# Splitting two late query-weight loads by partition and one cache-shift copy into uneven shares on the SP queue

A Trainium2 kernel in raw Bass, reviewed for correctness before it was run.

## The reference

~~~python
import jax, jax.numpy as jnp
from jax import lax
import numpy as np
D_MODEL = 1024
BATCH = 1
SEQ = 256
DEPTH = 2
DEC_BATCH = 8
DEC_SEQ = 4
PAST_LEN = 2048
PAGE_SIZE = 128
HEAD_DIM = 64
MIX_WIDTH = D_MODEL
A_GROUPS = ((128, 1), (512, 4), (2048, 16))
A_HEADS_PER_GROUP = 2
A_HEADS = A_HEADS_PER_GROUP * len(A_GROUPS)
A_WIDTH = A_HEADS * HEAD_DIM
B_WIDTH = (MIX_WIDTH - A_WIDTH) // 2
C_WIDTH = MIX_WIDTH - A_WIDTH - B_WIDTH
C_HEADS = C_WIDTH // HEAD_DIM
CONV_WIDTH = 3
CHUNK = 128
BAND_BLOCK = 128
N_BUCKETS = 32
REL_MAX_DIST = 2048
PEER_HEADS = 8
N_KEYS = 128
N_EXPERTS = N_KEYS * N_KEYS
D_KEY = 256
TOPK_HALF = 16
TOPK = 16
PEER_BLOCK = 256
EPS = 1e-6
NEG = -1e30
SCALE = HEAD_DIM ** -0.5
IN_COLS = 3 * A_WIDTH + 3 * B_WIDTH + 2 * C_WIDTH
IN_SPLITS = (A_WIDTH, 2 * A_WIDTH, 3 * A_WIDTH, 3 * A_WIDTH + B_WIDTH, 3 * A_WIDTH + 2 * B_WIDTH,
             3 * A_WIDTH + 3 * B_WIDTH, 3 * A_WIDTH + 3 * B_WIDTH + C_WIDTH)
kernel_name = 'hymba_dilated_conv_gmlp_peer_step'
def _rms(x, g):
    xf = x.astype(jnp.float32)
    y = xf * lax.rsqrt(jnp.mean(xf * xf, axis=-1, keepdims=True) + EPS)
    return (y * g.astype(jnp.float32)).astype(x.dtype)
def _t5_bucket(dist):
    d = np.maximum(np.asarray(dist), 0)
    max_exact = N_BUCKETS // 2
    ratio = np.log(np.maximum(d, 1).astype(np.float32) / max_exact) / np.log(REL_MAX_DIST / max_exact)
    large = np.minimum(max_exact + (ratio * (N_BUCKETS - max_exact)).astype(np.int32), N_BUCKETS - 1)
    return np.where(d < max_exact, d, large).astype(np.int32)
def _mixer_front(xn, w_in, q_g, k_g, cv_g):
    shp = xn.shape[:-1]
    qa, ka, va, xb, gb, gc, cu, cv = jnp.split(xn @ w_in, IN_SPLITS, axis=-1)
    q = _rms(qa.reshape(*shp, A_HEADS, HEAD_DIM), q_g)
    k = _rms(ka.reshape(*shp, A_HEADS, HEAD_DIM), k_g)
    v = va.reshape(*shp, A_HEADS, HEAD_DIM)
    zb = gc * xb
    u = jax.nn.gelu(cu).reshape(*shp, C_HEADS, HEAD_DIM)
    vc = _rms(jax.nn.gelu(cv).reshape(*shp, C_HEADS, HEAD_DIM), cv_g)
    return q, k, v, zb, gb, u, vc
def _dilated_band_prompt(q, k, v, bias_tab, window, dil):
    b, s, h, dh = q.shape
    n_off = window // dil
    L = s // dil
    nb = -(-L // BAND_BLOCK)
    Lp = nb * BAND_BLOCK
    bp = b * dil
    def to_sub(t):
        t = t.reshape(b, L, dil, h, dh).transpose(0, 2, 1, 3, 4).reshape(bp, L, h, dh)
        return jnp.pad(t, ((0, 0), (0, Lp - L), (0, 0), (0, 0)))
    def two_blocks(t):
        prev = jnp.pad(t, ((0, 0), (BAND_BLOCK, 0), (0, 0), (0, 0)))[:, :Lp].reshape(bp, nb, BAND_BLOCK, h, dh)
        return jnp.concatenate([prev, t.reshape(bp, nb, BAND_BLOCK, h, dh)], axis=2)
    qb = to_sub(q).reshape(bp, nb, BAND_BLOCK, h, dh)
    kb = two_blocks(to_sub(k))
    vb = two_blocks(to_sub(v))
    qi = np.arange(BAND_BLOCK)[:, None]
    kj = np.arange(2 * BAND_BLOCK)[None, :]
    off = qi + BAND_BLOCK - kj
    band = (off >= 0) & (off <= n_off)
    mask = band[None] & ((np.arange(nb)[:, None, None] > 0) | (kj[None] >= BAND_BLOCK))
    bias = jnp.take(bias_tab, _t5_bucket(off * dil), axis=0).transpose(2, 0, 1).astype(jnp.float32)
    logits = jnp.einsum('bnqhd,bnkhd->bnhqk', qb, kb).astype(jnp.float32) * SCALE + bias
    logits = jnp.where(mask[None, :, None], logits, NEG)
    lse = jax.nn.logsumexp(logits, axis=-1)
    p = jnp.exp(logits - lse[..., None])
    o = jnp.einsum('bnhqk,bnkhd->bnqhd', p.astype(v.dtype), vb)
    o = o.reshape(b, dil, Lp, h, dh)[:, :, :L].transpose(0, 2, 1, 3, 4).reshape(b, s, h, dh)
    lse = lse.transpose(0, 1, 3, 2).reshape(b, dil, Lp, h)[:, :, :L].transpose(0, 2, 1, 3).reshape(b, s, h)
    return o, lse
def _dilated_gather_sample(q, kv_new, kv_buf, bias_tab, window, dil):
    t = q.shape[1]
    lb = kv_buf.shape[1]
    n_off = window // dil
    kv_all = jnp.concatenate([kv_buf, kv_new], axis=1)
    jj = np.arange(n_off + 1)
    idx = lb + np.arange(t)[:, None] - jj[None, :] * dil
    valid = idx >= 0
    g = kv_all[:, np.maximum(idx, 0)]
    bias = jnp.take(bias_tab, _t5_bucket(jj * dil), axis=0).T.astype(jnp.float32)
    logits = jnp.einsum('bthd,btkhd->bthk', q, g[:, :, :, 0]).astype(jnp.float32) * SCALE + bias[None, None]
    logits = jnp.where(valid[None, :, None, :], logits, NEG)
    lse = jax.nn.logsumexp(logits, axis=-1)
    p = jnp.exp(logits - lse[..., None])
    o = jnp.einsum('bthk,btkhd->bthd', p.astype(q.dtype), g[:, :, :, 1])
    return o, lse, kv_all[:, -lb:]
def _combine_groups(outs, lses):
    alpha = jax.nn.softmax(jnp.stack(lses, axis=0), axis=0)
    a = jnp.concatenate([o * alpha[i][..., None].astype(o.dtype) for i, o in enumerate(outs)], axis=-2)
    return a.reshape(*a.shape[:-2], A_WIDTH)
def _conv3(zz, w, t):
    y = w[0] * zz[:, :t]
    for j in range(1, CONV_WIDTH):
        y = y + w[j] * zz[:, j:j + t]
    return y
def _chunk_mlp_prompt(u, vc, ws, bs):
    b, s = u.shape[:2]
    wm = jnp.where(np.tril(np.ones((CHUNK, CHUNK), bool)), ws, 0)
    vr = vc.reshape(b, s // CHUNK, CHUNK, C_HEADS, HEAD_DIM)
    mix = jnp.einsum('hts,bnshd->bnthd', wm, vr) + bs.T[:, :, None]
    return u * mix.reshape(b, s, C_HEADS, HEAD_DIM)
def _chunk_mlp_sample(u, vc, ws, bs):
    t = u.shape[1]
    wm = jnp.where(np.tril(np.ones((t, t), bool)), ws[:, :t, :t], 0)
    return u * (jnp.einsum('hts,bshd->bthd', wm, vc) + bs[:, :t].T[:, :, None])
def _merge_out(ya, yb, yc, w_out):
    yc = yc.reshape(*yc.shape[:-2], C_WIDTH)
    return jnp.concatenate([ya, yb, yc], axis=-1) @ w_out
def _peer(xn, wq, k1, k2, eu, ev):
    shp = xn.shape
    xt = xn.reshape(-1, shp[-1])
    n = xt.shape[0]
    blk = min(PEER_BLOCK, n)
    nblk = -(-n // blk)
    xt = jnp.pad(xt, ((0, nblk * blk - n), (0, 0))).reshape(nblk, blk, shp[-1])
    def one_block(xb):
        q = (xb @ wq).reshape(blk, PEER_HEADS, 2, D_KEY // 2)
        s1 = jnp.einsum('nhd,kd->nhk', q[:, :, 0], k1).astype(jnp.float32)
        s2 = jnp.einsum('nhd,kd->nhk', q[:, :, 1], k2).astype(jnp.float32)
        t1, i1 = lax.top_k(s1, TOPK_HALF)
        t2, i2 = lax.top_k(s2, TOPK_HALF)
        cand = (t1[..., :, None] + t2[..., None, :]).reshape(blk, PEER_HEADS, TOPK_HALF * TOPK_HALF)
        ts, ti = lax.top_k(cand, TOPK)
        e = (jnp.take_along_axis(i1, ti // TOPK_HALF, axis=-1) * N_KEYS
             + jnp.take_along_axis(i2, ti % TOPK_HALF, axis=-1))
        g = jax.nn.softmax(ts, axis=-1)
        hid = jax.nn.gelu(jnp.einsum('nd,nhkd->nhk', xb, eu[e]))
        return jnp.einsum('nhk,nhkd->nd', (g * hid).astype(xb.dtype), ev[e])
    y = lax.map(one_block, xt)
    return y.reshape(nblk * blk, shp[-1])[:n].reshape(shp)
def _layer_prompt(x, rel_bias, lp):
    (g_mix, w_in, q_g, k_g, conv_w, cv_g, c_ws, c_bs, w_out, g_ffn, pq, pk1, pk2, pu, pv) = lp
    s = x.shape[1]
    q, k, v, zb, gb, u, vc = _mixer_front(_rms(x, g_mix), w_in, q_g, k_g, cv_g)
    outs, lses, kv_rows = [], [], []
    for i, (win, dil) in enumerate(A_GROUPS):
        sl = slice(i * A_HEADS_PER_GROUP, (i + 1) * A_HEADS_PER_GROUP)
        o, lse = _dilated_band_prompt(q[:, :, sl], k[:, :, sl], v[:, :, sl], rel_bias[:, sl], win, dil)
        outs.append(o)
        lses.append(lse)
        kv_rows.append(jnp.stack([k[:, :, sl], v[:, :, sl]], axis=2)[:, s - min(win, s):])
    ya = _combine_groups(outs, lses)
    zz = jnp.pad(zb, ((0, 0), (CONV_WIDTH - 1, 0), (0, 0)))
    yb = gb * _conv3(zz, conv_w, s)
    conv_rows = zz[:, -(CONV_WIDTH - 1):]
    yc = _chunk_mlp_prompt(u, vc, c_ws, c_bs)
    h = x + _merge_out(ya, yb, yc, w_out)
    y = h + _peer(_rms(h, g_ffn), pq, pk1, pk2, pu, pv)
    return y, kv_rows, conv_rows
def _layer_sample(x, kv_bufs, conv_buf, rel_bias, lp):
    (g_mix, w_in, q_g, k_g, conv_w, cv_g, c_ws, c_bs, w_out, g_ffn, pq, pk1, pk2, pu, pv) = lp
    t = x.shape[1]
    q, k, v, zb, gb, u, vc = _mixer_front(_rms(x, g_mix), w_in, q_g, k_g, cv_g)
    kv_new = jnp.stack([k, v], axis=2)
    outs, lses, new_bufs = [], [], []
    for i, (win, dil) in enumerate(A_GROUPS):
        sl = slice(i * A_HEADS_PER_GROUP, (i + 1) * A_HEADS_PER_GROUP)
        o, lse, nbuf = _dilated_gather_sample(q[:, :, sl], kv_new[:, :, :, sl], kv_bufs[i], rel_bias[:, sl], win, dil)
        outs.append(o)
        lses.append(lse)
        new_bufs.append(nbuf)
    ya = _combine_groups(outs, lses)
    zz = jnp.concatenate([conv_buf, zb], axis=1)
    yb = gb * _conv3(zz, conv_w, t)
    new_conv = zz[:, -(CONV_WIDTH - 1):]
    yc = _chunk_mlp_sample(u, vc, c_ws, c_bs)
    h = x + _merge_out(ya, yb, yc, w_out)
    y = h + _peer(_rms(h, g_ffn), pq, pk1, pk2, pu, pv)
    return y, new_bufs, new_conv, vc
def setup_inputs(seed: int = 0) -> dict:
    key = jax.random.key(seed)
    ks = jax.random.split(key, 24)
    f32 = jnp.float32
    def nrm(k, shape, scale):
        return jax.random.normal(k, shape, f32) * scale
    return {
        'x_prompt': nrm(ks[0], (BATCH, SEQ, D_MODEL), 1.0),
        'x_sample': nrm(ks[1], (DEC_BATCH, DEC_SEQ, D_MODEL), 1.0),
        'cache_a_kv_w128': nrm(ks[2], (DEPTH, DEC_BATCH, min(A_GROUPS[0][0], PAST_LEN), 2, A_HEADS_PER_GROUP, HEAD_DIM), 1.0),
        'cache_a_kv_w512': nrm(ks[3], (DEPTH, DEC_BATCH, min(A_GROUPS[1][0], PAST_LEN), 2, A_HEADS_PER_GROUP, HEAD_DIM), 1.0),
        'cache_a_kv_w2048': nrm(ks[4], (DEPTH, DEC_BATCH, min(A_GROUPS[2][0], PAST_LEN), 2, A_HEADS_PER_GROUP, HEAD_DIM), 1.0),
        'state_b_conv': nrm(ks[5], (DEPTH, DEC_BATCH, CONV_WIDTH - 1, B_WIDTH), 1.0),
        'rel_bias': nrm(ks[6], (N_BUCKETS, A_HEADS), 0.5),
        'norm_mix': 1.0 + nrm(ks[7], (DEPTH, D_MODEL), 0.05),
        'w_in': nrm(ks[8], (DEPTH, D_MODEL, IN_COLS), D_MODEL ** -0.5),
        'q_norm': 1.0 + nrm(ks[9], (DEPTH, HEAD_DIM), 0.05),
        'k_norm': 1.0 + nrm(ks[10], (DEPTH, HEAD_DIM), 0.05),
        'conv_w': nrm(ks[11], (DEPTH, CONV_WIDTH, B_WIDTH), CONV_WIDTH ** -0.5),
        'c_v_norm': 1.0 + nrm(ks[12], (DEPTH, C_HEADS, HEAD_DIM), 0.05),
        'c_ws': nrm(ks[13], (DEPTH, C_HEADS, CHUNK, CHUNK), CHUNK ** -0.5),
        'c_bs': 1.0 + nrm(ks[14], (DEPTH, C_HEADS, CHUNK), 0.1),
        'w_out': nrm(ks[15], (DEPTH, MIX_WIDTH, D_MODEL), MIX_WIDTH ** -0.5),
        'norm_ffn': 1.0 + nrm(ks[16], (DEPTH, D_MODEL), 0.05),
        'peer_wq': nrm(ks[17], (DEPTH, D_MODEL, PEER_HEADS * D_KEY), D_MODEL ** -0.5),
        'peer_k1': nrm(ks[18], (DEPTH, N_KEYS, D_KEY // 2), (D_KEY // 2) ** -0.5),
        'peer_k2': nrm(ks[19], (DEPTH, N_KEYS, D_KEY // 2), (D_KEY // 2) ** -0.5),
        'peer_u': nrm(ks[20], (DEPTH, N_EXPERTS, D_MODEL), D_MODEL ** -0.5),
        'peer_v': nrm(ks[21], (DEPTH, N_EXPERTS, D_MODEL), 0.25),
    }
def reference(x_prompt, x_sample, cache_a_kv_w128, cache_a_kv_w512, cache_a_kv_w2048, state_b_conv,
              rel_bias, norm_mix, w_in, q_norm, k_norm, conv_w, c_v_norm, c_ws, c_bs, w_out, norm_ffn,
              peer_wq, peer_k1, peer_k2, peer_u, peer_v):
    yp, ys = x_prompt, x_sample
    kvp = [[], [], []]
    kvs = [[], [], []]
    convp, convs, cvs = [], [], []
    for l in range(DEPTH):
        lp = (norm_mix[l], w_in[l], q_norm[l], k_norm[l], conv_w[l], c_v_norm[l], c_ws[l], c_bs[l],
              w_out[l], norm_ffn[l], peer_wq[l], peer_k1[l], peer_k2[l], peer_u[l], peer_v[l])
        yp, rows, crow = _layer_prompt(yp, rel_bias, lp)
        ys, bufs, cbuf, vrows = _layer_sample(
            ys, (cache_a_kv_w128[l], cache_a_kv_w512[l], cache_a_kv_w2048[l]), state_b_conv[l], rel_bias, lp)
        for i in range(len(A_GROUPS)):
            kvp[i].append(rows[i])
            kvs[i].append(bufs[i])
        convp.append(crow)
        convs.append(cbuf)
        cvs.append(vrows)
    return (yp, ys,
            jnp.stack(kvp[0]), jnp.stack(kvs[0]),
            jnp.stack(kvp[1]), jnp.stack(kvs[1]),
            jnp.stack(kvp[2]), jnp.stack(kvs[2]),
            jnp.stack(convp), jnp.stack(convs),
            jnp.stack(cvs))
_drawn_inputs = setup_inputs
def setup_inputs(seed=0):
    import zlib
    import numpy as np
    out = dict(_drawn_inputs(seed))
    spreads = {}
    factors = {'q_norm': 5.394}
    for name, (base, spread) in spreads.items():
        noise = np.random.default_rng([zlib.crc32(name.encode()), seed]).standard_normal(out[name].shape)
        drawn = base * np.exp(spread * noise) if base else spread * noise
        out[name] = __import__('jax').numpy.asarray(drawn.astype(out[name].dtype))
    for name, factor in factors.items():
        out[name] = (out[name] * factor).astype(out[name].dtype)
    return out
~~~

## The kernel before

This version passed the check below.

Parts that the change does not touch are left out, as marked.

~~~python
from contextlib import ExitStack
import numpy as np
import concourse.bass as bass
from concourse import mybir
F32 = mybir.dt.float32
U32 = mybir.dt.uint32
ACT = mybir.ActivationFunctionType
ALU = mybir.AluOpType
AX = mybir.AxisListType
P = 128
D = 1024
DEPTH = 2
SEQ = 256
NB, NT = 8, 4
NS = NB * NT
TOKENS = SEQ + NS
TILES = 3
ROWS = (P, P, NS)
T0 = (0, P, 2 * P)
HD = 64
GROUPS = ((128, 1), (512, 4), (2048, 16))
NG = len(GROUPS)
HEADS = 2 * NG
AW = HEADS * HD
BW = (D - AW) // 2
CW = D - AW - BW
CH = CW // HD
IN_COLS = 3 * AW + 3 * BW + 2 * CW
KCH = D // P
TOK_W = 352
TOK = AW + CW
W_SLOT = KCH * TOK_W
PAIR = 2 * P
OUTS = ("A0", "B0", "A1", "B1", "q0", "q1", "q2", "k0", "k1", "k2", "AS", "BS", "xb0", "gc0", "xb1", "gc1",
        "T1", "T2", "u1", "u2", "mx0", "mx1", "gb0", "gb1")
BY_DVE = ("gc0", "gc1", "T2", "mx0", "mx1")
BY_ACT = tuple(n for n in OUTS if n not in BY_DVE or n == "T2")
CHUNKS = (("A", ("A0", "A1")), ("B", ("B0", "B1")), (0, ("q0", "q1")), (1, ("q2", "k0")), (2, ("k1", "k2")),
          ("A", ("AS",)), ("B", ("BS",)), (3, ("xb0", "gc0")), (4, ("xb1", "gc1")), (5, ("T1", "T2")),
          (6, ("u1", "u2")), (7, ("gb0", "gb1")))
N_IN, N_OUT, N_Q = len(CHUNKS), 4, 8
W_LOADS = (N_IN // 2 + 1, N_IN // 2 + 1)
HELD = 2
OUT_BANK = {name: n % 3 for n, name in enumerate(OUTS)} | {"B1": 3, "q0": 7}
CHUNK_OF = {name: c for c, (_, names) in enumerate(CHUNKS) for name in names}
IN_DONE = [OUTS.index(names[-1]) + 1 for _, names in CHUNKS]
N_BUCKETS = 32
REL_MAX = 2048
NEG = -1e30
EPS = 1e-6
SCALE = HD ** -0.5
PH = 8
NK = 128
NE = NK * NK
TOP = 16
PICKS = PH * TOP
GROUP = 2
COLS = 2 * PICKS + PICKS // 4
GROUPS_A_LAYER = COLS // GROUP
TILE_END = (2 * PICKS // 2 // GROUP, 2 * PICKS // GROUP, COLS // GROUP)
PARTS = ((0, 0, 1), (0, 1, 1), (0, 2, 2), (0, 4, 2), (0, 6, 2), (1, 0, 2), (1, 2, 2), (1, 4, 2), (1, 6, 2), (2, 0, 2))
NP = len(PARTS)
COL0 = (0, 16, 32, 64, 96, 128, 160, 192, 224, 256)
PART_AT = {c: p for p, c in enumerate(COL0)}
TOP_AFTER = (None, None, 5, 22, 37, 50, 58, 66, 76, 86)
MERGE_AFTER = (None, None, 6, 24, 39, 52, 60, 68, 78, 88)
PICK_AFTER = (None, 0, 9, 26, 42, 54, 63, 71, 81, 91)
GATE_AFTER = (None, 2, 11, 28, 44, 56, 64, 73, 83, 93)
COPY_AFTER = (None, None, 4, 21, 36, 47, 48, 49, 50, 56)
SCORE_AFTER = {2: 3, 3: 20, 4: 35, 5: 44, 9: 45}
COPY_LAG = 2
KEY_ORDER = (0, 4, 1, 5, 2, 6, 3, 7)
VALUE_ORDER = ((1, 5, 2, 6), (3, 7, 0, 4))
S_ROWS = {"AS": slice(2 * NS, 3 * NS), "BS": slice(3 * NS, 4 * NS)}
FIRST, REST, WHOLE = slice(0, P), slice(P, TOKENS), slice(0, TOKENS)
PROMPT, SAMPLES = slice(0, SEQ), slice(SEQ, TOKENS)
Q_ORDER = [(1, 0, FIRST), (1, 1, FIRST), (2, 0, FIRST), (2, 1, FIRST)]
Q_EARLY = len(Q_ORDER)
Q_ORDER += [(3, j, FIRST) for j in range(2)] + [(0, j, REST) for j in range(2)]
Q_ORDER += [(c, j, WHOLE) for c in (4, 5) for j in range(2)] + [(1, j, REST) for j in range(2)]
Q_ORDER += [(c, j, WHOLE) for c in (6, 7) for j in range(2)] + [(c, j, REST) for c in (2, 3) for j in range(2)]
CUTS = ((FIRST, (0, KCH)), (REST, (0, 4, KCH)), (WHOLE, (0, 3, 6, KCH)))
NQ = len(Q_ORDER)
QUERY_STEP = []
for _q in range(Q_EARLY, NQ):
    _cuts = [cuts for cols, cuts in CUTS if cols == Q_ORDER[_q][2]][0]
    QUERY_STEP += [(_q, k0, k1) for k0, k1 in zip(_cuts, _cuts[1:])]
H_BANK = (0, 1, 2, 0, 1, 2, 0, 1), (0, 1, 2, 3, 6, 7, 0, 1)
H_ORDER = (0, 1, 2, 3, 4, 5, 6, 7), (4, 5, 0, 1, 2, 3, 6, 7)
XN_GROUP = 58
PITCH = 384
LOW = -3.0e38
SLOTS = 13
SLOT_ORDER = (1, 2, 6, 0, 9, 10, 8, 7, 3, 4, 5, 11, 12)
FIRST_WRING, FIRST_QF = 9, 11
NOT_BEFORE = {7: 20, 5: 64, 3: 85, 4: 94, 11: 104, 12: 104}
BEFORE_W = 72
def slot_table():
    slot, before, use, count, last = [], [], [], [0] * SLOTS, [None] * SLOTS
    at = 0
    for n in range(COLS):
        while True:
            j = SLOT_ORDER[at % SLOTS]
            at += 1
            if n < NOT_BEFORE.get(j, 0):
                continue
            if FIRST_WRING <= j < FIRST_QF and n >= COLS - BEFORE_W:
                continue
            break
        slot.append(j)
        before.append(last[j])
        count[j] += 1
        use.append(count[j])
        last[j] = n
    return slot, before, use, count, max(last[FIRST_WRING:FIRST_QF])
SLOT_OF, BEFORE, USE, USES, LAST_WRING = slot_table()
def bucket(dist):
    d = np.maximum(np.asarray(dist), 0)
    half = N_BUCKETS // 2
    ratio = np.log(np.maximum(d, 1).astype(np.float32) / half) / np.log(REL_MAX / half)
    large = np.minimum(half + (ratio * (N_BUCKETS - half)).astype(np.int32), N_BUCKETS - 1)
    return np.where(d < half, d, large).astype(np.int32)
def shape_constants():
    prompt = np.zeros((N_BUCKETS + 1, NG, PITCH), np.float32)
    for g, (win, dil) in enumerate(GROUPS):
        for u in range(PITCH - 1):
            d = 255 - u
            if 0 <= d <= win and d % dil == 0:
                prompt[bucket(d), g, u] = 1
            else:
                prompt[N_BUCKETS, g, u] = NEG
    half = NS // 2
    sample = np.zeros((N_BUCKETS + 1, NG, NT, P + NS), np.float32)
    for g, (win, dil) in enumerate(GROUPS):
        for t in range(NT):
            for m in range(P):
                d = P + t - m if g == 0 else win - dil * m
                if d <= win:
                    sample[bucket(d), g, t, m] = 1
                else:
                    sample[N_BUCKETS, g, t, m] = NEG
            for n in range(NS):
                d = t - n % NT
                if d == 0 or (g == 0 and d > 0):
                    sample[bucket(d), g, t, P + n] = 1
                else:
# ... lines 147 to 164 left out
    sixteen = np.tile(np.arange(TOP, dtype=np.float32), (P, 1))
# ... lines 166 to 169 left out
def trunk(nc, io):
    ctx = ExitStack()
    with ctx:
        def sb(name, shape, dt=F32):
            return ctx.enter_context(nc.sbuf_tensor(name, shape, dt))
        def sem(name):
            return ctx.enter_context(nc.semaphore(name))
# ... lines 177 to 283 left out
        bank = [ctx.enter_context(nc.psum_tensor(f"bank{i}", [P, 512], F32)) for i in range(8)]
# ... lines 285 to 296 left out
        skew = nc.dram_tensor("skew", (HEADS, P, PITCH), F32, kind="Internal").ap()
# ... lines 298 to 315 left out
        pv_done, pv_copied, pvt_done, yas_done, yb_done = sem("pv_done"), sem("pv_copied"), sem("pvt_done"), sem("yas_done"), sem("yb_done")
        rows_out, shift_out, y_out, conv_kept = sem("rows_out"), sem("shift_out"), sem("y_out"), sem("conv_kept")
        h_ps, h_done, hsq_done, hms_ps, hroot_done, ht_done = (
            sem("h_ps"), sem("h_done"), sem("hsq_done"), sem("hms_ps"), sem("hroot_done"), sem("ht_done"))
# ... lines 320 to 322 left out
        xg_done, hsum_done, rcol_done = sem("xg_done"), sem("hsum_done"), sem("rcol_done")
        wq_loaded = [sem(f"wq_loaded{c}") for c in range(N_Q)]
        wo_loaded = [sem("wo_loaded1"), sem("wo_loaded2")]
        held_loaded, half_used, y_last_done = sem("held_loaded"), sem("half_used"), sem("y_last_done")
        score_ps, score_done, pick_done, gexp_done, idx_done, gate_done = (
            sem("score_ps"), sem("score_done"), sem("pick_done"), sem("gexp_done"), sem("idx_done"), sem("gate_done"))
        row_in = [sem(f"row_in{j}") for j in range(SLOTS)]
        dot_done, diag_done, v_used = sem("dot_done"), sem("diag_done"), sem("v_used")
        N_ROWS = 2 + NG * NT + 2 + 1
        ident = ident2[:, 0, :]
        def tile_of(group):
            return 0 if group < TILE_END[0] else 1 if group < TILE_END[1] else 2
        def region(p):
            _, h0, heads = PARTS[p]
            return 2 * NK * h0, 2 * NK * (h0 + heads)
        def q_count(chunk, j, cols):
            return Q_ORDER.index((chunk, j, cols)) + 1
        def cols_of(i):
            return slice(T0[i], T0[i] + ROWS[i])
        def mean_of(l, i):
            if i == 2 and l:
                return bank[6][:, KCH * NS:(KCH + 1) * NS]
            return bank[(2, 3, 7)[i]][:, 0:ROWS[i]]
        def wq_home(chunk):
            home = {0: ring[7], 1: flat_xn[:, D:3 * D], 2: ring[3], 3: ring[4], 4: ring[5], 5: route[:, 8 * NK:24 * NK], 6: ring[5], 7: flat_xn[:, D:3 * D]}
            return home[chunk]
        def hms_of(part):
            return bank[6][:, 256:256 + TOKENS - P] if part else bank[3][:, 0:P]
        def wo_home(chunk):
            return (wring[:, 0, 0:KCH * PAIR], ring[0], ring[4], wring[:, 1, 0:KCH * PAIR])[chunk]
        def w_target(l, c):
            return 16 * (W_LOADS[c % 2] * l + c // 2 + 1 - (l and c % 2 == HELD % 2 and c > HELD))
        def w_home(l, c):
            return flat_xn[:, 0:KCH * PAIR] if l and c == HELD else wring[:, c % 2, 0:KCH * PAIR]
        def out_bank(name):
            return bank[OUT_BANK[name]]
        def by_act(l, name):
            return len(BY_ACT) * l + BY_ACT.index(name) + 1
        def by_dve(l, name):
            return len(BY_DVE) * l + BY_DVE.index(name) + 1
        block = ctx.enter_context(nc.Block())
        @block.sync
        def _(sp):
            sp.dma_start(means[:, :, :], io["c_means"].rearrange("p (a n) -> p a n", a=2)).then_inc(x_loaded, 16)
            sp.dma_start(xr[:, :, :], io["x_cols"]).then_inc(x_loaded, 16)
            sp.dma_start(gains[:, :, :], io["gain_cols"]).then_inc(gain_loaded, 16)
            def load_w(l, c):
                if c < N_IN:
                    which = CHUNKS[c][0]
                    if which in ("A", "B"):
                        dst, src = wring[:, c % 2, 0:KCH * TOK_W], io["w_tok"][l, 0 if which == "A" else 1]
                    else:
                        dst, src = wring[:, c % 2, 0:KCH * PAIR], io["w_col"][l, which]
                else:
                    dst, src = wring[:, c % 2, 0:KCH * PAIR], io["w_out"][l, 3 * (c - N_IN)]
                sp.dma_start(dst, src).then_inc(w_loaded[c % 2], 16)
            def load_q(l, chunk):
                sp.dma_start(wq_home(chunk), io["peer_wq"][l, chunk]).then_inc(wq_loaded[chunk], 16)
            def load_o(l, chunk):
                sp.dma_start(wo_home(chunk), io["w_out"][l, chunk]).then_inc(wo_loaded[chunk - 1], 16)
            def shift(l, m):
                b, part = m // 3, m % 3
                for (win, _), src, dst, rows in zip(GROUPS, ("cache_a_kv_w128", "cache_a_kv_w512", "cache_a_kv_w2048"),
                                                    ("kvs128", "kvs512", "kvs2048"), (16, 64, 256)):
                    if (win == 2048) == (part == 2):
                        continue
                    d_ = io[dst].rearrange("l b r k h d -> l b (r k h d)")[l, b, 0:(win - NT) * 256].rearrange("(q n) -> q n", q=rows)
                    s_ = io[src].rearrange("l b r k h d -> l b (r k h d)")[l, b, NT * 256:win * 256].rearrange("(q n) -> q n", q=rows)
                    if win == 2048:
                        d_, s_ = d_[P * part:P * part + P], s_[P * part:P * part + P]
                    sp.dma_start(d_, s_).then_inc(shift_out, 16)
            load_w(0, 0)
            load_w(0, 1)
            for l in range(DEPTH):
                sp.dma_start(gcv[:, l, :], io["c_v_norm"].rearrange("l h d -> l (h d)")[l].partition_broadcast(P)).then_inc(small_loaded, 16)
                sp.dma_start(cwt[:, l, 0:2, :], io["conv_cols"][l, 0:2 * P].rearrange("(c p) j -> p c j", p=P)).then_inc(small_loaded, 16)
                sp.dma_start(cwt[0:64, l, 2, :], io["conv_cols"][l, 2 * P:BW]).then_inc(small_loaded, 16)
                sp.dma_start(cst[:, l, 0:2, :], io["state_cols"][l, 0:2 * P].rearrange("(c p) j -> p c j", p=P)).then_inc(small_loaded, 16)
                sp.dma_start(cst[0:64, l, 2, :], io["state_cols"][l, 2 * P:BW]).then_inc(small_loaded, 16)
                sp.dma_start(ktt[:, l, :, :], io["key_cols"][l]).then_inc(small_loaded, 16)
            for l in range(DEPTH):
                if l:
                    sp.wait_ge(v_used, COLS * (l - 1) + LAST_WRING + 1)
                    load_w(l, 0)
                    load_w(l, 1)
                if l:
                    sp.wait_ge(xs_ps, 6 * (l - 1) + 4)
                    sp.dma_start(w_home(l, HELD), io["w_col"][l, CHUNKS[HELD][0]]).then_inc(held_loaded, 16)
                for c in range(2, N_IN + 1):
                    if l and c == HELD:
                        sp.wait_ge(in_ps, len(OUTS) * l + IN_DONE[0])
                    else:
                        sp.wait_ge(in_ps, len(OUTS) * l + IN_DONE[0 if l and c == HELD + 2 else c - 2])
                        load_w(l, c)
                    for m in range(3 * (c - 2) // 2, 3 * (c - 1) // 2 if c < N_IN else 17):
                        shift(l, m)
                sp.wait_ge(probt_ps, 3 * (l + 1))
                load_o(l, 2)
                sp.wait_ge(pv_done, 4 * (l + 1))
                load_o(l, 1)
                for m in range(17, 19):
                    shift(l, m)
                sp.wait_ge(took_d, by_dve(l, "mx1"))
                sp.wait_ge(pvt_done, l + 1)
                load_q(l, 0)
                shift(l, 19)
                sp.wait_ge(in_ps, len(OUTS) * l + IN_DONE[N_IN - 1])
                load_w(l, N_IN + 1)
                sp.wait_ge(rows_out, 16 * N_ROWS * (l + 1))
                sp.wait_ge(h_ps, 16 * l + 1)
                load_q(l, 1)
                for m in range(20, 24):
                    shift(l, m)
                for chunk in (2, 4, 5):
                    load_q(l, chunk)
                sp.wait_ge(h_ps, 16 * l + 10)
                load_q(l, 3)
                sp.wait_ge(qf_ps, NQ * l + q_count(4, 1, WHOLE))
                load_q(l, 6)
                sp.wait_ge(qf_ps, NQ * l + q_count(1, 1, REST))
                load_q(l, 7)
            for i in range(2):
                sp.wait_ge(x_done, 3 * (DEPTH - 1) + i + 1)
                sp.dma_start(io["y_prompt"][0, i * P:(i + 1) * P], xn[:, i, :]).then_inc(y_out, 16)
            for half in range(2):
                sp.wait_ge(y_last_done, half + 1)
                sp.dma_start(io["y_sample"].rearrange("b t d -> (b t) d")[:, 512 * half:512 * half + 512],
                             xn[0:NS, 2, 512 * half:512 * half + 512]).then_inc(y_out, 16)
            sp.wait_ge(y_out, 64)
            sp.wait_ge(shift_out, 16 * 4 * NB * DEPTH)
            sp.wait_ge(rows_out, 16 * N_ROWS * DEPTH)
        @block.gpsimd
        def _(pool):
            pool.wait_ge(bias_wide, HEADS)
            pool.dma_start(skew.rearrange("h p n -> p h n"), wide[:, :, :]).then_inc(skew_written, 16)
            pool.wait_ge(w_loaded[1], 16)
            for b in KEY_ORDER:
                pool.dma_start(kc[b], io["cache_keys"][0, b]).then_inc(k_in[b], 16)
            for l in range(DEPTH):
                pool.dma_start(wmt[:, l, :, :], io["mix_cols"][l]).then_inc(mask_loaded, 16)
            pool.wait_ge(set_done, 1)
            for l in range(DEPTH):
                for b in range(NB):
                    r = slice(b * NT, b * NT + NT)
                    pool.dma_start(wss[r, l, :, r], io["mix_cols"][l, 0:NT, :, 0:NT]).then_inc(mask_loaded, 16)
                for h in range(CH):
                    r = slice(64 * ((h + 1) % 2), 64 * ((h + 1) % 2) + 64)
                    pool.dma_start(mixb[r, l, (h + 1) // 2, :], io["c_bs"][l, h].partition_broadcast(64)).then_inc(mixb_loaded, 16)
            pool.wait_ge(skew_written, 16)
            pool.dma_start(toep[:, :, :], bass.AP(tensor=skew.tensor, offset=P - 1,
                                                  ap=[[PITCH - 1, P], [P * PITCH, HEADS], [1, 2 * P]])).then_inc(toep_loaded, 16)
            def load_k(l, b):
                pool.dma_start(kc[b], io["cache_keys"][l, b]).then_inc(k_in[b], 16)
            def load_v(l, b):
                pool.dma_start(vc[b], io["cache_values"][l, b]).then_inc(v_in[b], 16)
            for l in range(0, DEPTH):
                if l:
                    pool.wait_ge(v_used, COLS * l)
                    for b in KEY_ORDER:
                        load_k(l, b)
                    pool.wait_ge(xs_ps, 6 * l)
                    pool.wait_ge(in_ps, len(OUTS) * l + IN_DONE[HELD])
                else:
                    pool.wait_ge(bias_ps, HEADS + 1)
                pool.memset(flat_xn[:, 0:2400 + NG * 2 * NS], 0.0).then_inc(qz_clear, 1)
                if l == 0:
                    pool.wait_ge(mask_loaded, 16 * DEPTH * (1 + NB))
                    pool.affine_select(out=wmt[:, :, :, :].rearrange("p l h n -> p (l h) n"), in_=wmt[:, :, :, :].rearrange("p l h n -> p (l h) n"),
                                       pattern=[[0, DEPTH * CH], [1, P]], compare_op=ALU.is_ge, fill=0.0, base=0, channel_multiplier=-1)
                    pool.affine_select(out=wss[:, :, :, :].rearrange("p l h n -> p (l h) n"), in_=wss[:, :, :, :].rearrange("p l h n -> p (l h) n"),
                                       pattern=[[0, DEPTH * CH], [1, NS]], compare_op=ALU.is_ge, fill=0.0, base=0,
                                       channel_multiplier=-1).then_inc(mix_ready, 1)
                pool.wait_ge(qk_done, 6 * (l + 1))
                pool.memset(pz, 0.0).then_inc(pz_clear, 1)
                pool.wait_ge(key_ps, NB * l + 1)
                load_v(l, NB - 1)
                for n in range(1, NB - 1):
                    pool.wait_ge(key_ps, NB * l + n + 1)
                    load_v(l, KEY_ORDER[n])
                pool.wait_ge(key_ps, NB * (l + 1))
                load_v(l, 0)
                pool.dma_start(io["k_cols"][l], kt[:, :, 0:SEQ]).then_inc(rows_out, 16)
                pool.wait_ge(vc_done, 2 * (l + 1))
                pool.dma_start(io["v_rows"][l].rearrange("(i p) n -> p i n", p=P), tok[:, 0:2, 0:AW]).then_inc(rows_out, 16)
                pool.dma_start(io["chunk_v"].rearrange("l b t h d -> l (b t) (h d)")[l], tok[0:NS, 2, AW:TOK]).then_inc(rows_out, 16)
                pool.wait_ge(row_copied, l + 1)
                out_s = [io["kvs128"], io["kvs512"], io["kvs2048"]]
                for g, (win, _) in enumerate(GROUPS):
                    for t in range(NT):
# ... lines 512 to 543 left out
        def _(a):
# ... lines 545 to 585 left out
            def tok_out(l, name):
                i = 2 if name[1] == "S" else int(name[1])
                r, b = ROWS[i], out_bank(name)[S_ROWS[name] if i == 2 else slice(0, P), :]
                vals = kvn[:, 1, :] if i == 2 else tok[:, i, 0:AW]
                a.wait_ge(in_ps, len(OUTS) * l + OUTS.index(name) + 1)
                if name[0] == "A":
                    a.activation(vals[0:r, 0:TOK_W], b[:, 0:TOK_W], ACT.Copy).then_inc(took_a, 1)
# ... lines 593 to 604 left out
            def qk_out(l, j):
                name = ("q0", "q1", "q2", "k0", "k1", "k2")[j]
                b = out_bank(name)
                a.wait_ge(in_ps, len(OUTS) * l + OUTS.index(name) + 1)
                a.activation(raw[:, j, :], b[:, 0:TOKENS], ACT.Copy)
                a.activation(sqb[:, j, :], b[:, 0:TOKENS], ACT.Square).then_inc(took_a, 1)
# ... lines 611 to 613 left out
            def col_out(l, name, dst, func=ACT.Copy):
                w = dst.shape[0]
                a.wait_ge(in_ps, len(OUTS) * l + OUTS.index(name) + 1)
                a.activation(dst, out_bank(name)[0:w, 0:TOKENS], func).then_inc(took_a, 1)
            def exps(l, slot, n, logits):
# ... lines 619 to 682 left out
            def qf_copy(l, q):
                chunk, j, c = Q_ORDER[q]
                a.wait_ge(qf_ps, NQ * l + q + 1)
                a.activation(qf[:, 2 * chunk + j, c], bank[2 * (chunk % 2) + j][:, c], ACT.Copy).then_inc(qf_done, 1)
            def weigh_last(n):
                a.wait_ge(dot_done, GROUPS_A_LAYER * DEPTH + n - COLS + GROUP)
# ... lines 689 to 722 left out
            for l in range(0, DEPTH):
# ... lines 724 to 768 left out
                col_out(l, "xb1", xbt[:, 1, :])
                a.wait_ge(in_ps, len(OUTS) * l + OUTS.index("T1") + 1)
                a.activation(xbt[0:64, 2, :], out_bank("T1")[0:64, 0:TOKENS], ACT.Copy)
                a.activation(gu[64:128, 0, :], out_bank("T1")[64:128, 0:TOKENS], ACT.Gelu_apprx_tanh).then_inc(took_a, 1)
                exps(l, 2, P, lgp[:, 0])
                prob_copy(l, 1, 1)
                a.wait_ge(in_ps, len(OUTS) * l + OUTS.index("T2") + 1)
                a.activation(gt[0:64, 2, :], out_bank("T2")[64:128, 0:TOKENS], ACT.Copy).then_inc(took_a, 1)
                col_out(l, "u1", gu[:, 1, :], ACT.Gelu_apprx_tanh)
# ... lines 778 to 801 left out
                for b in range(GROUPS_A_LAYER):
# ... lines 803 to 812 left out
                    if b in (1, 2):
                        qf_copy(l, QUERY_STEP[b - 1][0])
                    if 2 <= b - COPY_LAG < len(QUERY_STEP) and QUERY_STEP[b - COPY_LAG][2] == KCH:
                        qf_copy(l, QUERY_STEP[b - COPY_LAG][0])
                    for p in range(2, NP):
# ... lines 818 to 834 left out
        def _(v):
# ... lines 836 to 922 left out
            def read_logits(l, q):
                n = P * (q + 1)
                for heads, b in lg_ps[q]:
                    k = len(heads)
                    hs = slice(heads[0], heads[-1] + 1, 2)
                    v.scalar_tensor_tensor(out=lgp[:, q, hs, 0:n], in0=b.rearrange("p (h n) -> p h n", h=k),
# ... lines 929 to 954 left out
            def conv_in(l, ch, name):
                w = P if ch < 2 else 64
                b = out_bank(name)
                v.wait_ge(in_ps, len(OUTS) * l + OUTS.index(name) + 1)
                v.wait_ge(took_a, by_act(l, ("xb0", "xb1", "T1")[ch]))
                v.tensor_tensor(zt[0:w, ch, 2:2 + SEQ], b[0:w, 0:SEQ], xbt[0:w, ch, 0:SEQ], ALU.mult)
# ... lines 961 to 981 left out
            def mixed(l, i):
                b = out_bank("mx0" if i == 0 else "mx1")
                at_, r, c = 3 * P if i == 2 else 0, ROWS[i], cols_of(i)
                m = b[:, at_:at_ + 3 * r].rearrange("p (c n) -> p c n", c=3)
                if i == 2:
                    by_batch = dict(b=NB, t=NT)
# ... lines 988 to 1126 left out
            for l in range(0, DEPTH):
# ... lines 1128 to 1175 left out
                conv_keep(l)
                v.wait_ge(in_ps, len(OUTS) * l + OUTS.index("mx1") + 1)
                v.wait_ge(took_a, by_act(l, "u2"))
                v.wait_ge(mixb_loaded, 16 * CH * DEPTH)
# ... lines 1180 to 1224 left out
        def _(pe):
# ... lines 1226 to 1302 left out
            def sample_keys(l, n, between=()):
# ... lines 1304 to 1308 left out
                for c in range(9):
                    for b in pair:
# ... lines 1311 to 1316 left out
                        if c == 8:
                            last.then_inc(key_ps, 1)
                    if c % 2 and c // 2 < len(between):
                        out(l, *between[c // 2])
            def new_logits(l):
# ... lines 1322 to 1358 left out
                    pe.wait_ge(row_copied, l + 1)
                    pe.wait_ge(slog_read, l + 1)
                else:
                    pe.wait_ge(max_done, 3 * l + 2)
                    pe.wait_ge(probt_done, 3 * l + 1)
                for heads, b in lg_ps[q]:
                    for j, h in enumerate(heads):
                        r = slice(64 * (h % 2), 64 * (h % 2) + 64)
                        last = pe.matmul(b[:, n * j:n * j + n], qt[r, h // 2, q * P:q * P + P], kt[r, h // 2, 0:n], start=True, stop=True)
                last.then_inc(logit_ps, 1)
            def turn_probs(l, slot, q):
                pe.wait_ge(prob_done, 3 * l + slot + 1)
                for h in range(HEADS):
                    for kb in range(q + 1):
                        j = h * (q + 1) + kb
                        last = pe.transpose(prob_banks[q][j // 4][:, (j % 4) * P:(j % 4 + 1) * P], lgp[:, q, h, kb * P:kb * P + P], ident)
                last.then_inc(probt_ps, 1)
            def values(l, slot, q):
                pe.wait_ge(probt_done, 3 * l + slot + 1)
                for g, kb, side in [(g, kb, side) for g in range(NG) for kb in range(q + 1) for side in range(2)]:
                        h = 2 * g + side
                        r = slice(64 * (h % 2), 64 * (h % 2) + 64)
                        j = h * (q + 1) + kb
                        last = pe.matmul(ya_bank[q][r, (h // 2) * P:(h // 2 + 1) * P], tok[:, kb, h * HD:h * HD + HD],
                                         (pt0 if q == 0 else pt1)[:, j, :], start=(kb == 0), stop=(kb == q))
                last.then_inc(ya_ps, 1)
            def mix(l, i):
                name = "mx0" if i == 0 else "mx1"
                if i < 2:
                    bank_free(l, name)
                at_, r = 3 * P if i == 2 else 0, ROWS[i]
                for c in range(3):
                    o = out_bank(name)[:, at_ + c * r:at_ + (c + 1) * r]
                    for h in range(max(0, 2 * c - 1), 2 * c + 1):
                        rows = slice(64 * ((h + 1) % 2), 64 * ((h + 1) % 2) + 64)
                        wt = wmt[:, l, h, :] if i < 2 else wss[:, l, h, :]
                        last = pe.matmul(o[rows, :], tok[0:r, i, AW + h * HD:AW + h * HD + HD], wt, start=True, stop=True)
                if i != 1:
                    last.then_inc(in_ps, 1)
            def score(l, p):
                o = bank[score_bank[p]]
                i, h0, heads = PARTS[p]
                if i == 2:
                    for q in range(4):
                        for j in range(4):
                            last = pe.matmul(o[NS * q:NS * q + NS, j * P:(j + 1) * P], qf[:, 4 * q + j, SEQ:TOKENS], ktt[:, l, j % 2, :],
                                             start=True, stop=True)
                else:
                    for j in range(2 * heads):
                        last = pe.matmul(o[:, j * P:(j + 1) * P], qf[:, 2 * h0 + j, cols_of(i)], ktt[:, l, j % 2, :],
                                         start=True, stop=True)
                last.then_inc(score_ps, 1)
            def queries(l, q, k0=0, k1=KCH):
                chunk, j, c = Q_ORDER[q]
                w = wq_home(chunk).rearrange("p (k n) -> p k n", k=KCH)
                pe.wait_ge(wq_loaded[chunk], 16 * (l + 1))
                if c.stop == TOKENS:
                    pe.wait_ge(ht_done, KCH * (l + 1))
                same = [p for p in range(q) if Q_ORDER[p][0] % 2 == chunk % 2 and Q_ORDER[p][1] == j]
                if same:
                    pe.wait_ge(qf_done, NQ * l + same[-1] + 1)
                elif q == 1:
                    pe.wait_ge(hroot_done, 2 * l + 1)
                elif q in (2, 3):
                    pe.wait_ge(h_done, 16 * l + KCH + 7 + j)
                for k in range(k0, k1):
                    last = pe.matmul(bank[2 * (chunk % 2) + j][:, c], w[:, k, j * P:j * P + P], xt[:, k, c],
                                     start=(k == 0), stop=(k == KCH - 1))
                if k1 == KCH:
                    last.then_inc(qf_ps, 1)
            def first_query(l, k):
                w = wq_home(0).rearrange("p (k n) -> p k n", k=KCH)
                pe.wait_ge(wq_loaded[0], 16 * (l + 1))
                pe.wait_ge(xg_done, KCH * l + k + 1)
                for j in range(2):
                    last = pe.matmul(bank[6 + j][:, 0:P], w[:, k, j * P:j * P + P], xt[:, k, FIRST], start=(k == 0), stop=(k == KCH - 1))
                    if k == KCH - 1:
                        last.then_inc(q0_ps, 1)
            def first_mean(l):
                pe.wait_ge(hsum_done, l + 1)
                pe.matmul(hms_of(0), means[:, 0, :], hsq[:, 0, FIRST], start=True, stop=True).then_inc(hms_ps, 1)
            def project(l, part, j, ks=range(KCH)):
                c = (FIRST, REST)[part]
                chunk, side = H_ORDER[part][j] // 2, H_ORDER[part][j] % 2
                w = wo_home(chunk).rearrange("p (k n) -> p k n", k=KCH)
                if chunk in (0, 3):
                    pe.wait_ge(w_loaded[chunk % 2], w_target(l, N_IN + chunk % 2))
                else:
                    pe.wait_ge(wo_loaded[chunk - 1], 16 * (l + 1))
                if part == 0 and j >= 3:
                    pe.wait_ge(h_done, 16 * l + j - 2)
                first, end = (ks[0] == 0), (len(ks) == KCH or ks[0] == 3 or ks[0] == 4)
                if part == 1 and j < 2 and ks[0] == 0:
                    pe.wait_ge(h_done, 16 * l + KCH - 1 + j)
                if part == 1 and j in (2, 3):
                    pe.wait_ge(qf_done, NQ * l + j - 1)
                if part == 1 and j in (4, 5):
                    pe.wait_ge(score_done, NP * l + j - 3)
                if part == 1 and j in (6, 7):
                    pe.wait_ge(h_done, 16 * l + KCH + j - 5)
                for k in ks:
                    last = pe.matmul(bank[H_BANK[part][j]][:, c], w[:, k, side * P:(side + 1) * P], yt[:, k, c],
                                     start=(first and k == ks[0]), stop=(end and k == ks[-1]))
                if end:
                    last.then_inc(h_ps, 1)
            def mean_square(l, part, k):
                pe.wait_ge(hsq_done, 16 * l + 8 * part + k + 1)
                last = pe.matmul(hms_of(part), means[:, 0, :], hsq[:, H_ORDER[part][k], (FIRST, REST)[part]], start=(k == 0), stop=(k == KCH - 1))
                if k == KCH - 1:
                    last.then_inc(hms_ps, 1)
            def token_rows(l, i):
# ... lines 1470 to 1503 left out
            for l in range(0, DEPTH):
# ... lines 1505 to 1601 left out
                for n in range(COLS):
# ... lines 1603 to 1609 left out
                    if n == GROUP - 1:
                        queries(l, 3)
                        pe.wait_ge(score_done, NP * l + 1)
                        for k in range(KCH):
                            mean_square(l, 1, k)
                    if n % GROUP and b < len(QUERY_STEP):
                        queries(l, *QUERY_STEP[b])
                    if n % GROUP and b == SCORE_AFTER[2]:
# ... lines 1618 to 1662 left out
_INS = ("cache_a_kv_w128", "cache_a_kv_w512", "cache_a_kv_w2048", "rel_bias", "c_v_norm", "c_bs")
_OUTS = (("y_prompt", (1, SEQ, D)), ("y_sample", (NB, NT, D)),
         ("kvs128", (DEPTH, NB, 128, 2, 2, HD)), ("kvs512", (DEPTH, NB, 512, 2, 2, HD)), ("kvs2048", (DEPTH, NB, 2048, 2, 2, HD)),
         ("k_cols", (DEPTH, P, NG, SEQ)), ("v_rows", (DEPTH, SEQ, AW)), ("conv_rows", (DEPTH, BW, 2 + 2 * NB)),
         ("chunk_v", (DEPTH, NB, NT, CH, HD)))
def laid_out(inputs):
# ... lines 1669 to 1687 left out
    arrays["w_out"] = by_chunk(inputs["w_out"], N_OUT)
    arrays["peer_wq"] = by_chunk(inputs["peer_wq"], N_Q)
    arrays["conv_cols"] = np.ascontiguousarray(inputs["conv_w"].transpose(0, 2, 1))
    arrays["state_cols"] = np.ascontiguousarray(inputs["state_b_conv"].transpose(0, 3, 1, 2)).reshape(DEPTH, BW, 2 * NB)
# ... lines 1692 to 1694 left out
    mid = inputs["cache_a_kv_w512"].reshape(DEPTH, NB, P, 4, 2, P)
    far = inputs["cache_a_kv_w2048"].reshape(DEPTH, NB, P, 16, 2, P)[:, :, :, 0:4]
    rows = np.concatenate([mid, far, near], axis=3)
    arrays["cache_keys"] = np.ascontiguousarray(rows[:, :, :, :, 0].transpose(0, 1, 4, 3, 2))
# ... lines 1699 to 1703 left out
def returned(got):
# ... lines 1705 to 1708 left out
    return (got["y_prompt"], got["y_sample"],
            np.ascontiguousarray(kv[:, :, SEQ - P:, :, 0]), got["kvs128"],
            np.ascontiguousarray(kv[:, :, :, :, 1]), got["kvs512"],
            np.ascontiguousarray(kv[:, :, :, :, 2]), got["kvs2048"],
            np.ascontiguousarray(conv[:, :, 0:2].transpose(0, 2, 1)).reshape(DEPTH, 1, 2, BW),
            np.ascontiguousarray(conv[:, :, 2:].reshape(DEPTH, BW, NB, 2).transpose(0, 2, 3, 1)),
            got["chunk_v"])
def kernel(**inputs):
# ... lines 1717 to 1720 left out
    io = {name: nc.dram_tensor(name, a.shape, F32, kind="ExternalInput").ap() for name, a in arrays.items()}
    for name, shape in _OUTS:
        io[name] = nc.dram_tensor(name, shape, F32, kind="ExternalOutput").ap()
# ... lines 1724 to 1727 left out
~~~

## The change

The change reshapes some traffic on the SP queue so that the DMA engines are loaded differently. Query-weight chunks 6 and 7 are loaded as sixteen pieces of eight partitions each. In the second layer, the first half-shift of the 2048-row cache for batch 0 is cut into eight shares of 15, 13, ..., 1 rows plus a remainder, so that each share runs on a chosen number of engines. The waits on the three semaphores are raised to the new increment counts.

~~~diff
--- before.py
+++ after.py
@@ -87,8 +87,11 @@
     QUERY_STEP += [(_q, k0, k1) for k0, k1 in zip(_cuts, _cuts[1:])]
 H_BANK = (0, 1, 2, 0, 1, 2, 0, 1), (0, 1, 2, 3, 6, 7, 0, 1)
 H_ORDER = (0, 1, 2, 3, 4, 5, 6, 7), (4, 5, 0, 1, 2, 3, 6, 7)
 XN_GROUP = 58
+WQ_PIECES = 16
+SHARES = (15, 13, 11, 9, 7, 5, 3, 1)
+SHARE = 4079
 PITCH = 384
 LOW = -3.0e38
 SLOTS = 13
 SLOT_ORDER = (1, 2, 6, 0, 9, 10, 8, 7, 3, 4, 5, 11, 12)
@@ -377,8 +380,11 @@
                     dst, src = wring[:, c % 2, 0:KCH * PAIR], io["w_out"][l, 3 * (c - N_IN)]
                 sp.dma_start(dst, src).then_inc(w_loaded[c % 2], 16)
             def load_q(l, chunk):
                 sp.dma_start(wq_home(chunk), io["peer_wq"][l, chunk]).then_inc(wq_loaded[chunk], 16)
+            def load_q_rows(l, chunk):
+                for r in range(0, P, P // WQ_PIECES):
+                    sp.dma_start(wq_home(chunk)[r:r + P // WQ_PIECES], io["peer_wq"][l, chunk, r:r + P // WQ_PIECES]).then_inc(wq_loaded[chunk], 16)
             def load_o(l, chunk):
                 sp.dma_start(wo_home(chunk), io["w_out"][l, chunk]).then_inc(wo_loaded[chunk - 1], 16)
             def shift(l, m):
                 b, part = m // 3, m % 3
@@ -390,8 +396,17 @@
                     s_ = io[src].rearrange("l b r k h d -> l b (r k h d)")[l, b, NT * 256:win * 256].rearrange("(q n) -> q n", q=rows)
                     if win == 2048:
                         d_, s_ = d_[P * part:P * part + P], s_[P * part:P * part + P]
                     sp.dma_start(d_, s_).then_inc(shift_out, 16)
+            def shift_shares(l, b):
+                d_ = io["kvs2048"].rearrange("l b r k h d -> l b (r k h d)")[l, b, 0:(2048 - NT) * 128]
+                s_ = io["cache_a_kv_w2048"].rearrange("l b r k h d -> l b (r k h d)")[l, b, NT * 256:NT * 256 + (2048 - NT) * 128]
+                at_ = 0
+                for k in SHARES:
+                    sp.dma_start(d_[at_:at_ + SHARE * k].rearrange("(q n) -> q n", q=k),
+                                 s_[at_:at_ + SHARE * k].rearrange("(q n) -> q n", q=k)).then_inc(shift_out, 16)
+                    at_ += SHARE * k
+                sp.dma_start(d_[at_:].rearrange("(q n) -> q n", q=16), s_[at_:].rearrange("(q n) -> q n", q=16)).then_inc(shift_out, 16)
             load_w(0, 0)
             load_w(0, 1)
             for l in range(DEPTH):
                 sp.dma_start(gcv[:, l, :], io["c_v_norm"].rearrange("l h d -> l (h d)")[l].partition_broadcast(P)).then_inc(small_loaded, 16)
@@ -414,9 +429,12 @@
                     else:
                         sp.wait_ge(in_ps, len(OUTS) * l + IN_DONE[0 if l and c == HELD + 2 else c - 2])
                         load_w(l, c)
                     for m in range(3 * (c - 2) // 2, 3 * (c - 1) // 2 if c < N_IN else 17):
-                        shift(l, m)
+                        if l and m == 0:
+                            shift_shares(l, 0)
+                        else:
+                            shift(l, m)
                 sp.wait_ge(probt_ps, 3 * (l + 1))
                 load_o(l, 2)
                 sp.wait_ge(pv_done, 4 * (l + 1))
                 load_o(l, 1)
@@ -437,20 +455,20 @@
                     load_q(l, chunk)
                 sp.wait_ge(h_ps, 16 * l + 10)
                 load_q(l, 3)
                 sp.wait_ge(qf_ps, NQ * l + q_count(4, 1, WHOLE))
-                load_q(l, 6)
+                load_q_rows(l, 6)
                 sp.wait_ge(qf_ps, NQ * l + q_count(1, 1, REST))
-                load_q(l, 7)
+                load_q_rows(l, 7)
             for i in range(2):
                 sp.wait_ge(x_done, 3 * (DEPTH - 1) + i + 1)
                 sp.dma_start(io["y_prompt"][0, i * P:(i + 1) * P], xn[:, i, :]).then_inc(y_out, 16)
             for half in range(2):
                 sp.wait_ge(y_last_done, half + 1)
                 sp.dma_start(io["y_sample"].rearrange("b t d -> (b t) d")[:, 512 * half:512 * half + 512],
                              xn[0:NS, 2, 512 * half:512 * half + 512]).then_inc(y_out, 16)
             sp.wait_ge(y_out, 64)
-            sp.wait_ge(shift_out, 16 * 4 * NB * DEPTH)
+            sp.wait_ge(shift_out, 16 * (4 * NB * DEPTH + len(SHARES)))
             sp.wait_ge(rows_out, 16 * N_ROWS * DEPTH)
         @block.gpsimd
         def _(pool):
             pool.wait_ge(bias_wide, HEADS)
@@ -1410,9 +1428,9 @@
                 last.then_inc(score_ps, 1)
             def queries(l, q, k0=0, k1=KCH):
                 chunk, j, c = Q_ORDER[q]
                 w = wq_home(chunk).rearrange("p (k n) -> p k n", k=KCH)
-                pe.wait_ge(wq_loaded[chunk], 16 * (l + 1))
+                pe.wait_ge(wq_loaded[chunk], 16 * (WQ_PIECES if chunk > 5 else 1) * (l + 1))
                 if c.stop == TOKENS:
                     pe.wait_ge(ht_done, KCH * (l + 1))
                 same = [p for p in range(q) if Q_ORDER[p][0] % 2 == chunk % 2 and Q_ORDER[p][1] == j]
                 if same:
~~~

## The check

The check is the build for the chip, then a run in the instruction-level simulator with its race detector on. The run must end, and the outputs must be finite and agree with the reference within bounds. The ways it can end:

A. it passes
B. a data race: two accesses to the same memory (SBUF, PSUM or DRAM) that nothing orders, a PSUM bank conflict among them
C. a semaphore race: a wait that different increments can meet, or an increment or clear that is not ordered with a wait and can change what the wait sees
D. deadlock or hang: instructions wait on each other for ever, whether the build finds the cycle, the simulator stops, or the run times out
E. NaN or inf turns up in an output or on the way
F. wrong values: finite, but they differ from the reference by more than the check allows
G. a read of memory that was never written or still holds another tile's data, or an access out of bounds
H. the build refuses the kernel: no space, an operand or instruction that the hardware rules do not allow, or a check of the builder such as low-precision accumulation
I. the chip stops the program with an error

## The review, before the run

**Query-weight loads, chunks 6 and 7.** `load_q_rows` loops `for r in range(0, P, P // WQ_PIECES)`, so r = 0, 8, ..., 120. That is 16 pieces of 8 partitions, together exactly 128 rows, with no overlap. Source and destination use the same slice, and both were already passed whole as [P, 2048]. `wq_home` results are rearranged as `"p (k n) -> p k n"`, so they are two-dimensional and a slice of dim 0 is a partition slice.

Each piece adds 16 to `wq_loaded[chunk]`, giving 256 per layer. PE waits for `16 * (WQ_PIECES if chunk > 5 else 1) * (l + 1)`, which is 256 and then 512. Each value is the sum of every increment issued so far, so no subset of pieces can satisfy it early.

Layer 1 pieces cannot leak into a layer 0 wait. They are issued after `sp.wait_ge(qf_ps, NQ * l + ...)` with l = 1, and PE reaches that count only after all layer 0 queries. Chunks 0 to 5 still use `load_q` and a wait of 16 per layer. `first_query` waits only on `wq_loaded[0]`.

**Reuse of the homes.** Chunk 6 goes to `ring[5]`, which chunk 4 used. The load still follows the wait for `q_count(4, 1, WHOLE)`, the last use of chunk 4 in `Q_ORDER`. Chunk 7 goes to `flat_xn[:, D:3 * D]`, which chunk 1 used. It still follows `q_count(1, 1, REST)`, chunk 1's last use. PE reads only after the full count, so a later writer ordered behind `qf_ps` is also behind all the pieces. The gather that next takes slot 5 is in omitted lines, and its ordering is unchanged.

**Cache shift.** The old `shift(1, 0)` has b = 0, part = 0, and its `continue` test skips windows 128 and 512. It therefore issued one DMA, over 128 rows of 2044 elements: 261632 elements from destination offset 0 and source offset 1024.

`shift_shares` slices `0:(2048 - NT) * 128`, which is the same 261632, and the same source offset `NT * 256`. The shares sum to 64, and 64 × 4079 = 261056. The remainder is 576 = 16 × 36, so `"(q n) -> q n", q=16` divides evenly. The pieces are disjoint and end where `shift(1, 1)` begins. The pool's new-row writes are past 2044 × 256, outside this range.

**Count on `shift_out`.** Nine DMAs replace one, a net of 8 = `len(SHARES)`. The branch `if l and m == 0` is taken once: only l = 1, c = 2 yields m = 0, from `range(0, 1)`. The total is 64 + 8 = 72 DMAs, or 1152, equal to the final wait `16 * (4 * NB * DEPTH + len(SHARES))`. No visible code waits on intermediate values.

**DMA shape rules.** The Trainium skill's DMA page says an HWDGE copy uses the largest k ≤ 16 dividing both outer dims, and that the sequencer posts the missing 16 − k. Odd counts such as 13 or 1 therefore still give 16 in total. 4079 is prime, so a merged contiguous pattern would split by the same factor. A row is 16316 bytes, and the descriptor count is far below 65,535 even at one descriptor per element. The 144-byte rows of the remainder are slow but legal. fp32 alignment holds throughout.

**Deadlock.** The SP wait order is unchanged. The new DMAs add no waits, and each has its increment.

**Numerics and uninitialised reads.** The same bytes land in the same places, and every partition of each weight home is written before the full count.

**Least trust.** A wait on `wq_loaded[6]`, `wq_loaded[7]` or `shift_out` in an omitted line would keep the old count. For the weights, the loads are all in the visible SP block and their readers, `queries` and `first_query`, are visible as well. The shift copies only move external inputs to external outputs, which gives no other engine a reason to wait on them.

Chances: A 93%, B 2%, C 1%, D 1%, E 0%, F 1%, G 0.5%, H 1.5%, I 0%.

Forecast: A

## The result

The version passed the check. It also gave the right result on a Trainium2 chip.

## Which parts matter

Each of these was run through the same check:

- the change without its part at lines 452 to 1414 (from `sp.wait_ge(shift_out, 16 * 4 * NB * DEPTH)`) of the kernel before: failed with a semaphore race ("SemaphoreRace: PE (I-10159) waits for semaphore $199 wq_loaded6 >= 16, which can be met by SP (I-141) (incremented it to 16) and also by SP (I-156) (incremented it to 256): on hardware the wait may pass after either.")

## Why

The change adds increments to three semaphores, `wq_loaded[6]`, `wq_loaded[7]` and `shift_out`. It holds because each visible wait on them was raised to the sum of all increments that can have been issued by then.

**Weight chunks 6 and 7.** `for r in range(0, P, P // WQ_PIECES)` gives 16 pieces of 8 partitions, covering rows 0 to 127 once each. Each adds 16, so a layer adds 256. The reader waits with `pe.wait_ge(wq_loaded[chunk], 16 * (WQ_PIECES if chunk > 5 else 1) * (l + 1))`, which is 256 and then 512.

In the check, nothing orders the increments of the sixteen copies on their shared semaphore among themselves. On that semaphore, a wait equal to all that has been issued proves that every piece has landed; in this kernel a wait for less does not. Layer 1 pieces are issued behind `sp.wait_ge(qf_ps, NQ * l + q_count(4, 1, WHOLE))` or its chunk 1 counterpart with l = 1. PE reaches those counts only after the layer 0 queries, so layer 1 increments cannot help a layer 0 wait.

One run decides this point. Without the part that raises the waits, the check reports that PE waits for `wq_loaded6 >= 16`, "which can be met by SP (I-141) (incremented it to 16) and also by SP (I-156) (incremented it to 256)". The two values are those of the first and the sixteenth piece. A wait for 16 would let PE read `ring[5]` before any piece is known to be whole. By the engine-count rule that the review cites, a piece of 8 partitions uses at most 8 engines and the sequencer posts the other counts at once, so two issued pieces can already make 16 with no data landed (not run on a chip).

**Reuse of the homes.** Chunk 6 lands in `ring[5]` after chunk 4's last query, and chunk 7 in `flat_xn[:, D:3 * D]` after chunk 1's. The waits before the two calls are unchanged. Placing a call before its wait could have overwritten weights still in use (not run).

**The cache shift.** The replaced copy, `shift(1, 0)`, moved 128 rows of 2044 elements, 261632 in all. The shares sum to 64, and 64 × 4079 = 261056. The last copy takes the other 576 elements as 16 rows of 36. Both sides use the same running `at_`, and the source starts at `NT * 256` as before. The ranges are therefore disjoint and complete. Since 64 and 261632 both divide by 16, the remainder does so for any `SHARE` below 4088; a `SHARES` list with another sum could leave a remainder that breaks the last `rearrange` (not run).

**The final count.** Nine copies stand for one, and `if l and m == 0` holds once, at l = 1 and c = 2. The total is 64 + 8 = 72 copies, or 1152. That equals `16 * (4 * NB * DEPTH + len(SHARES))`. The old value, 1024, would have been reachable before the last copies landed.

**Not settled.** The run with a part left out reverted the `shift_out` wait and the PE wait together, and its report names only `wq_loaded6`. It does not show what the old `shift_out` value alone would have done. No run isolates `wq_loaded7`, the shares or the row pieces. The gather that next fills slot 5 is ordered in lines left out above; the passing check covers it, but the text does not show the wait. Nothing shown measures whether the new split is faster.

## On a chip

The version gave the right result on a Trainium2 chip, so the result is not open for that run. What neither that result nor the simulator pass shows is how many engines each share really uses and whether the load is better balanced; the Trainium skill's page "DMA: Bandwidth & Descriptors" gives the rule for the engine count, but no timing or trace is shown.

## The review in hindsight

The forecast was right. The deciding step was the sentence "Each value is the sum of every increment issued so far, so no subset of pieces can satisfy it early", together with the check that layer 1 pieces cannot be issued before layer 0's queries are done. The run with the waits put back shows that this was the live risk: it fails on `wq_loaded6`, with the values 16 and 256 that the review's count implies.

The arithmetic on the shares (64 × 4079 + 576 = 261632) and on `shift_out` (72 × 16 = 1152) closed the other two places. The review also named what it trusted least, a stale wait in lines left out, and gave a reason for discounting it. The check's pass bears that out. No real flaw stands out.

## What to carry to other kernels

When one DMA is split into several on the same semaphore, raise each wait that must cover the split copy to the sum of all increments issued through its last piece, earlier loop trips included. The run above with the old wait of 16 failed as a semaphore race, because the first piece and the last could both meet it. Then check that the next trip's pieces cannot be issued before this trip's waits have passed, and that the pieces and their remainder cover the old range exactly once.
